# A change to a kernel

A Trainium2 kernel in Tile. Each change is traced through the code before it is run; then its result is given, and at the end why.

## The inputs

From the reference program:

~~~python
D_MODEL = 1024
BATCH = 1
SEQ = 512
DEPTH = 2
CHUNK = 64
Q_BLOCK = 128
N_HEADS = 4
HEAD_DIM = 128
BRANCH_W = N_HEADS * HEAD_DIM
RET_DK = HEAD_DIM
RET_DV = HEAD_DIM
GLA_DK = HEAD_DIM // 2
GLA_DV = HEAD_DIM
GLA_LOWRANK = 16
GLA_TAU = 16.0
FOX_D = HEAD_DIM
N_BRANCH = 3
D_FF = 2816
CONV_W = 3
ROPE_BASE = 10000.0
EPS = 1e-6
IN_SPLITS = (
    N_HEADS * RET_DK, N_HEADS * RET_DK, N_HEADS * RET_DV, N_HEADS * RET_DV,
    N_HEADS * GLA_DK, N_HEADS * GLA_DK, N_HEADS * GLA_DV, GLA_LOWRANK, N_HEADS * GLA_DV,
    N_HEADS * FOX_D, N_HEADS * FOX_D, N_HEADS * FOX_D, N_HEADS,
)
IN_W = sum(IN_SPLITS)
F32 = jnp.float32
N_MIXERS = 2
POOL_WINDOWS = (2, 4, 8, 16)
N_POOL_GROUPS = len(POOL_WINDOWS)
POOL_GROUP_DIM = D_MODEL // N_POOL_GROUPS
HEAD_DIM_2 = 64
N_HEADS_2 = D_MODEL // HEAD_DIM_2
D_ATTN = N_HEADS_2 * HEAD_DIM_2
ATTN_PATTERNS = ((128, 1), (512, 4), (2048, 16))
N_ATTN_GROUPS = len(ATTN_PATTERNS)
ROPE_THETA = 10000.0
NEG_INF = -1e30
def setup_inputs(seed=0):
    out = dict(first_inputs(seed))
    for name, value in second_inputs(seed + 1).items():
        if name != "x":
            out[name + "_2"] = value
    return out
def setup_inputs(seed=0):
    import zlib
    import numpy as np
    out = dict(_drawn_inputs(seed))
    spreads = {}
    factors = {'norm1_g': 4.917,
     'norm2_g': 5.738,
     'b_gla_a': 6.53,
     'b_fox_f': 6.911,
     'ret_norm_g': 8.0,
     'gla_norm_g': 8.0,
     'q_norm_g': 8.0,
     'k_norm_g': 8.0,
     'b_mg': 8.0,
     'b_conv': 8.0,
     'norm_mix_2': 8.0,
     'norm_ffn_2': 8.0,
     'pool_scale_2': 8.0,
     'attn_w_qkv_2': 3.392,
     'attn_w_out_2': 3.322}
    for name, (base, spread) in spreads.items():
        noise = np.random.default_rng([zlib.crc32(name.encode()), seed]).standard_normal(out[name].shape)
        drawn = base * np.exp(spread * noise) if base else spread * noise
        out[name] = jnp.asarray(drawn.astype(out[name].dtype))
    for name, factor in factors.items():
        out[name] = (out[name] * factor).astype(out[name].dtype)
    return out
~~~

## The kernel

This version passes the check below. Parts that the changes do not touch are left out, as marked.

~~~python
import math
from contextlib import ExitStack
import numpy as np
import concourse.bass as bass
import concourse.tile as tile
from concourse import mybir
from concourse.masks import make_identity
F32 = mybir.dt.float32
F32R = mybir.dt.float32r
AF = mybir.ActivationFunctionType
ALU = mybir.AluOpType
AX = mybir.AxisListType
# ... lines 13 to 18 left out
LA, LD = 2, 1
NG, NT = 31, 8
NADA = 16 + 4 * (8 + 12)
OFF_IN = dict(rq=0, rk=512, rv=1024, rg=1536, gq=2048, gk=2304, gv=2560, glr=3072, gg=3088, fq=3600, fk=4112, fv=4624, ff=5136)
_PL = dict(n1=8, n2=8, bada=48, retg=4, glag=1, qg=1, kg=1, bmg=24, bconv=22, wc0=22, wc1=22, wc2=22, bfox=1)
# ... lines 24 to 27 left out
        _PO[_k, _l] = _o
        _o += _n
for _k, _n in (("c", 8), ("nmix0", 8), ("nmix1", 8), ("nffn0", 8), ("nffn1", 8), ("nfin", 8), ("pscale", 8)):
    _PO[_k] = _o
# ... lines 32 to 38 stand in the diff
    f = np.float32
    i = np.arange(128)
    j = np.arange(512)
    cst = np.zeros((128, NCST), f)
    neg = f(-1e30)
    cst[:, 128:256] = np.where(i[None, :] >= i[:, None], f(0), neg)
    cst[:, 0:128] = cst[:, 256:384] = np.where(i[:, None] >= i[None, :], f(0), neg)
    cst[:, 384:512] = np.where((i[:, None] >= i[None, :]) & (i[:, None] % 4 == i[None, :] % 4), f(0), neg)
    cst[:, 512:640] = (i[:, None] > i[None, :]) & (i[:, None] // 64 == i[None, :] // 64)
    for n in range(2):
        cst[:, 640 + n] = i // 64 == n
    for r in range(4):
        cst[:, 642 + r] = i // 32 == r
        cst[:, 646 + r] = i % 4 == r
    cst[:, 650] = np.where((i // 32) % 2 == 0, 0.125, 0)
# ... lines 54 to 65 stand in the diff
        c, s = np.cos(ang).astype(f), np.sin(ang).astype(f)
        n = nrow // half
        C = np.concatenate([c] * n, 0)
        Sg = np.concatenate([s] * (n // 2) + [-s] * (n // 2), 0)
        return C, Sg
    C, Sg = rope_tab(64, 128)
    cr = np.concatenate([C, Sg], 1)
    half = 32
    inv = f(1.0) / (f(10000.0) ** (np.arange(0, 64, 2, dtype=f) / f(64)))
    ang = (np.arange(512, dtype=f)[None, :] * inv.astype(f)[:, None]).astype(f)
    c, s = np.cos(ang).astype(f), np.sin(ang).astype(f)
    C = np.concatenate([c] * 4, 0)
    Sg = np.concatenate([s, s, -s, -s], 0)
    perm = (4 * np.arange(128)[None, :] + np.arange(4)[:, None]).reshape(-1)
    cd2 = np.concatenate([C, Sg, C[:, perm], Sg[:, perm]], 1)
    cr2 = np.zeros((128, 8, 128), f)
# ... lines 82 to 84 left out
    for ib in range(4):
        for t in range(128):
            cr2[32 * ib + t // 4, 4 + ib, t] = 1
    return dict(cst=cst, cd=cd, cr=cr, cd2=cd2.astype(f), cr2=cr2.reshape(128, 1024))
def emit(tc, A, log, stop=None, dump=None):
    nc = tc.nc
    ctx = ExitStack()
    sb = ctx.enter_context(tc.tile_pool(name="sb", bufs=1))
# ... lines 93 to 95 left out
    def nm(p):
        uid[0] += 1
        return f"{p}_{uid[0]}"
    def g4(p, dt=F32, shape=(128, 1024)):
        return sb.tile(list(shape), dt, tag="g4", bufs=NG, name=nm(p))
    def t2(p, dt=F32):
        return sb.tile([128, 512], dt, tag="t2", bufs=NT, name=nm(p))
    def c16(p, dt=F32):
        return sb.tile([128, 16], dt, tag="c16", bufs=20, name=nm(p))
    def mmb():
        return pp.tile([128, 512], F32, tag="mm", bufs=5, name=nm("mm"))
    def sdb():
        return pp.tile([128, 512], F32, tag="sd", bufs=3, name=nm("sd"))
    V, ACT, PL, PE = nc.vector, nc.scalar, nc.gpsimd, nc.tensor
# ... lines 110 to 112 left out
    def dmp(name, ap):
        if dump is not None and name in dump:
            nc.sync.dma_start(dump[name], ap)
    par = sb.tile([128, NPAR], F32, name="par")
# ... lines 117 to 124 stand in the diff
    caus = cst[:, 0:128]
    ones = sb.tile([128, 2], F32, name="ones")
    mhalf = sb.tile([128, 16], F32, name="mhalf")
    nc.vector.memset(ones, 1.0)
    nc.vector.memset(mhalf, -0.5)
    one = ones[:, 0:1]
    def pc(key, l=None, i=0, n=1):
        o = _PO[key if l is None else (key, l)] + i
        return par[:, o:o + n]
# ... lines 134 to 140 stand in the diff
            t = g4("w")
            nc.sync.dma_start(t, wall[st["dma"]])
            stage[st["dma"]] = t
            st["dma"] += 1
    def w_hi(c):
        while st["hi"] <= min(c, NCH - 1):
            i = st["hi"]
            w_dma(i)
            his[i] = g4("wh", F32R)
            ACT.copy(his[i], stage[i])
            st["hi"] += 1
    def prep_to(c, eng=None):
# ... lines 153 to 159 stand in the diff
            st["prep"] += 1
    def take(spec):
        i = st["pos"]
        st["pos"] += 1
        log.append(spec)
        c, o = divmod(i, 8)
        prep_to(c + st["la"])
# ... lines 167 to 170 left out
    def tw(t, n=128):
        h, l, o = t
        return h[:, o:o + n], l[:, o:o + n]
    def cols(c0, n=128):
        return ((c0, n, 0),)
    def mm3(ps, t, x, start, stop):
        wh, wl = tw(t)
        xh, xl = x
        PE.matmul(ps, wh, xh, start=start, stop=False)
        PE.matmul(ps, wh, xl, start=False, stop=False)
        PE.matmul(ps, wl, xh, start=False, stop=stop)
# ... lines 182 to 188 left out
    def pump(n=2, ada=True):
        tick[0] += 1
        tick[1] = True
        k = 0
        while k < len(side) and n:
            try:
                r = next(side[k])
            except StopIteration:
                side.pop(k)
                continue
            k += 1
            if r is not False:
                n -= 1
        if ada and adaq:
            try:
                next(adaq[0])
            except StopIteration:
                adaq.pop(0)
        tick[1] = False
# ... lines 208 to 222 stand in the diff
        ps = [mmb() for _ in range(4)]
        kk = 8 // nt
        for k in range(8):
            ts = [take((name, idx, k * 128, c)) for c in cs]
            assert ts[0][0] is ts[-1][0]
            wh, wl = tw(ts[0], ncol)
            for tb in range(4):
                xh, xl = view(k, tb)
                PE.matmul(ps[tb][:, 0:ncol], xh, wh, start=k == 0, stop=False)
                PE.matmul(ps[tb][:, 0:ncol], xl, wh, start=False, stop=False)
# ... lines 233 to 238 left out
    def colsum(out, sq, c0, n):
        p = sdb()
        for i in range(n):
            PE.transpose(p[:, i * 128:(i + 1) * 128], sq[:, c0 + i * 128:c0 + (i + 1) * 128], ident)
        V.tensor_reduce(out, p[:, 0:n * 128].rearrange("p (a b) -> p a b", a=n), axis=AX.X, op=ALU.add)
# ... lines 244 to 246 left out
    def bcast(ps, r, n):
        for i in range(n):
            PE.transpose(ps[:, i * 128:(i + 1) * 128], r[:, i:i + 1].to_broadcast([128, 128]), ident)
# ... lines 250 to 284 left out
    def steps(g, n):
        for _ in range(n):
            next(g, None)
# ... lines 288 to 300 left out
    def upd_sq(upd):
        def f(m, ps):
            upd(m, ps, 0, 512)
            if m == 0:
                sqa["acc"] = sb.tile([128, 512], F32, tag="acc", bufs=1, name=nm("acc"))
# ... lines 306 to 309 left out
                PL.tensor_tensor(sqa["acc"], sqa["acc"], q, op=ALU.add)
        return f
    def boundary(name, idx, nk, k0, xs, upd, norm, cons):
        wt = {m: [take((name, idx, (k0 + k) * 128, cols(m * 128))) for k in range(nk)] for m in (6, 7)}
        pa = {6: mmb(), 7: mmb()}
        pb = {6: sdb(), 7: sdb()}
        sq = {}
        def half(m, ps, a, ka=0, kb=None):
            for k in range(ka, nk if kb is None else kb):
                xh, xl = xs[k]
                mm3(ps[m][:, 0:256], wt[m][k], (xh[:, a:a + 256], xl[:, a:a + 256]), k == 0, k == nk - 1)
        def fin(m, ps, a):
            upd(m, ps[m][:, 0:256], a, a + 256)
            sq[m, a] = t2("sqh")
            ACT.activation(sq[m, a][:, 0:256], x[m][:, a:a + 256], AF.Square)
        def tot(a):
            V.tensor_tensor(sqa["acc"][:, a:a + 256], sqa["acc"][:, a:a + 256], sq[6, a][:, 0:256], op=ALU.add)
            V.tensor_tensor(sqa["acc"][:, a:a + 256], sqa["acc"][:, a:a + 256], sq[7, a][:, 0:256], op=ALU.add)
        def sums(a):
            r = c16("rs")
            colsum(r[:, 0:2], sqa["acc"], a, 2)
            rstd_of(r[:, 0:2], 2, D)
            return r
        half(6, pa, 0)
        fin(6, pa, 0)
        half(7, pa, 0)
        fin(7, pa, 0)
        tot(0)
        c0 = st["pos"] // 8
        prep_to(c0 + 2)
        half(6, pb, 256)
        fin(6, pb, 256)
        ra = sums(0)
        prep_to(c0 + 3)
        half(7, pb, 256, 0, nk // 2)
        bA = sdb()
        bcast(bA, ra, 2)
        half(7, pb, 256, nk // 2)
        if norm is None:
            return bA, fin, tot, sums, pb
        Ac, Bc = norm()
        new_h()
        ng = norm_gen(0, 256, bA, Ac, Bc)
        steps(ng, 3)
        fin(7, pb, 256)
        xdone()
        steps(ng, 2)
        tot(256)
        steps(ng, 4)
        specs, evacs, view = cons
        ps = [mmb() for _ in range(4)]
        ct = {}
        def grp(k, a):
            for j in range(4):
                if a == 0:
                    ct[k, j] = take(specs(k, j))
                xh, xl = view(k, j, a)
                mm3(ps[j][:, a:a + 256], ct[k, j], (xh, xl), k == 0, k == 7)
        for k in range(4):
            grp(k, 0)
        rb = sums(256)
        for k in range(4, 7):
            grp(k, 0)
        bB = sdb()
        bcast(bB, rb, 2)
        ng = norm_gen(256, 512, bB, Ac, Bc)
        steps(ng, 9)
        grp(7, 0)
        for k in range(8):
            grp(k, 256)
        for j in range(4):
            evacs[j](ps[j])
        pump()
    hview = lambda k, j, a: (h[k][:, 0, a:a + 256], h[k][:, 1, a:a + 256])
    modc = {}
    cact = sb.tile([128, 8], F32, name="cact")
    def ada_gen():
# ... lines 387 to 394 left out
        def fin(l, g, acc):
            mc = modc[l][:, 4 * g:4 * g + 4]
            colsum(mc, acc, 0, 4)
            V.tensor_tensor(mc, mc, pc("bada", l, 4 * g, 4), op=ALU.add)
            done.add((l, g))
        late = None
        for n, (l, g) in enumerate(seq):
            if l not in modc:
                modc[l] = sb.tile([128, 48], F32, tag="modc", bufs=2, name=nm("modc"))
            acc = sb.tile([128, 512], F32, tag="adaacc", bufs=2, name=nm("adaacc"))
            for cc in range(4):
# ... lines 406 to 409 left out
                for j in range(2):
                    kk = 2 * cc + j
# ... lines 412 to 428 left out
    def mod_norm(l, which, gkey):
        def f():
            need_mod(l, range(6 * which, 6 * which + 4))
            ab = c16("ab")
# ... lines 433 to 448 left out
    def rope_evac(dst, C, Sg):
        def f(m, ps):
            a, b = t2("ra"), t2("rb")
# ... lines 452 to 454 left out
            PL.tensor_tensor(dst, a, b, op=ALU.add)
        return f
    hx = lambda: xs_of(h)
    def attention1(l, group1):
        F = Flags()
        rgs = [g4("rgs", shape=(128, 2, 512)) for _ in range(2)]
# ... lines 461 to 479 stand in the diff
        tview = lambda k, tb: (h[k][:, 0, tb * 128:(tb + 1) * 128], h[k][:, 1, tb * 128:(tb + 1) * 128])
        W = ("w_in", (l,))
        hg = c16("hg")
        V.tensor_scalar(hg[:, 0:4], pc("retg", l, 0, 4), 0.5, None, op0=ALU.mult)
        V.tensor_scalar(hg[:, 4:5], pc("glag", l), 0.5, None, op0=ALU.mult)
        V.tensor_scalar(hg[:, 5:6], pc("qg", l), 128 ** -0.5, None, op0=ALU.mult)
        hb = sb.tile([128, 24], F32, tag="hb", bufs=1, name=nm("hb"))
        V.tensor_scalar(hb, pc("bmg", l, 0, 24), 0.5, None, op0=ALU.mult)
        w2b = sb.tile([17, 256], F32, tag="w2b", bufs=1, name=nm("w2b"))
        nc.sync.dma_start(w2b, A["w2b"][l])
# ... lines 490 to 492 left out
        rv = [g4("rv", shape=(128, 2, 512)) for _ in range(2)]
# ... lines 494 to 506 left out
        def blk3(b4, b2):
            return [b4[:, 0:512], b4[:, 512:896], b2[:, 0:256], b4[:, 896:1024]]
        def scores3():
            p0, p1, p2 = sdb(), sdb(), sdb()
            return [p0[:, 0:512], p1[:, 0:384], p2[:, 0:256], p1[:, 384:512]]
        def norm_out(key, hd, po, gcol, sil):
# ... lines 513 to 523 left out
            pt = sdb()
            for tb in range(4):
                PE.transpose(pt[:, tb * 128:(tb + 1) * 128], o[:, tb * 128:(tb + 1) * 128], ident)
            V.scalar_tensor_tensor(q, pt, gcol, sil, op0=ALU.mult, op1=ALU.mult)
            t = g4("br", F32R, (128, 2, 512))
            split(t, q, PL)
            outs[key, hd] = t
            F.add((key, hd))
            yield
        def ret_gen(hd):
# ... lines 534 to 552 stand in the diff
        gl = {}
        misc = sb.tile([128, 4, 36], F32, tag="misc", bufs=1, name=nm("misc"))
        V.memset(misc, 1.0)
        gk = g4("gk", shape=(128, 4, 256))
        gv = [g4("gv", shape=(128, 2, 512)) for _ in range(2)]
        gq = g4("gq", shape=(128, 2, 512))
        def decay_gen():
            ps = sdb()
            for tb in range(4):
                PE.transpose(ps[0:36, tb * 128:(tb + 1) * 128], misc[:, tb], ident)
# ... lines 563 to 574 left out
            la = g4("la")
            for i in range(2):
                ACT.activation(e[:, i * 512:(i + 1) * 512], p[i], AF.Abs)
                ACT.activation(e[:, i * 512:(i + 1) * 512], e[:, i * 512:(i + 1) * 512], AF.Exp, scale=-1.0)
            for i in range(2):
                V.tensor_scalar(la[:, i * 512:(i + 1) * 512], p[i], 0.0, None, op0=ALU.min)
            yield
            ACT.activation(e, e, AF.Ln, bias=1.0)
            ACT.activation(fp[0], fp[0], AF.Ln, bias=1.0)
# ... lines 584 to 589 stand in the diff
            for hd in range(4):
                nc.scalar.dma_start(gl["cB"][hd // 2][:, hd % 2], scr[hd:hd + 1].to_broadcast([128, 512]))
            F.add("cum")
# ... lines 593 to 609 stand in the diff
            gl["S"] = {}
            for pr in range(2):
                pk = [sdb(), sdb()]
                for n in range(8):
                    r0 = 64 * (n % 2)
                    for hh in range(2):
                        hd = 2 * pr + hh
                        PE.matmul(pk[n % 2][64 * hh:64 * hh + 64, (n // 2) * 128:(n // 2) * 128 + 128],
                                  gk[r0:r0 + 64, n // 2, hd * 64:hd * 64 + 64],
# ... lines 619 to 627 left out
        def gla_gen(hd):
# ... lines 629 to 632 left out
            po = sdb()
# ... lines 634 to 648 left out
        for hd in range(4):
# ... lines 650 to 662 left out
        def gate_y(n, m, bx):
            th = t2("gt")
            def gate_evac(_, ps):
                ACT.activation(th, ps, AF.Tanh, scale=0.5, bias=hb[:, n * 8 + m:n * 8 + m + 1])
            prodF("w_mg", (l,), 0, 8, hs, gate_evac, c0=cols(n * 1024 + 128 * m))
            def y_evac(_, ps):
                if n == 0:
                    V.scalar_tensor_tensor(mix[m], th, 1.0, ps, op0=ALU.add, op1=ALU.mult)
                else:
                    V.scalar_tensor_tensor(th, th, 1.0, ps, op0=ALU.add, op1=ALU.mult)
                    if n == 1:
                        PL.tensor_tensor(mix[m], mix[m], th, op=ALU.add)
                    else:
# ... lines 676 to 682 stand in the diff
        mark(f"ret{l}")
        bx = bx_of("ret")
        for hd in range(4):
            dmp(f"ret{l}{hd}", outs["ret", hd].bitcast(F32))
        for m in range(8):
            gate_y(0, m, bx)
        fqk = [g4("fqk", shape=(128, 2, 512)) for _ in range(4)]
        fv = [g4("fv", shape=(128, 2, 512)) for _ in range(2)]
# ... lines 691 to 700 left out
        def fn_gen(i, raw, ss):
# ... lines 702 to 708 left out
            for hd in range(4):
                p = sdb()
                for tb in range(4):
                    PE.transpose(p[:, tb * 128:(tb + 1) * 128], raw[tb // 2][:, tb % 2, hd * 128:(hd + 1) * 128], ident)
                ACT.activation(fqk[hd][:, i], p, AF.Copy, scale=gcol)
# ... lines 714 to 716 left out
        for i, key in enumerate(("fq", "fk")):
            raw = [g4("fraw", shape=(128, 2, 512)) for _ in range(2)]
            prodT(*W, OFF_IN[key], 512, tview, fn_evac(i, raw, c16("fss")))
# ... lines 720 to 725 stand in the diff
                             cB.rearrange("p (a b) -> p a b", a=4), op=ALU.subtract)
            yield
            q, k = fqk[hd][:, 0], fqk[hd][:, 1]
            p0, p1, p3 = sdb(), sdb(), sdb()
            sc = [p1[:, 256:384], p1[:, 0:256], p0[:, 0:384], p3[:, 0:512]]
            for ib in (3, 2, 1, 0):
                PE.matmul(sc[ib], q[:, ib * 128:(ib + 1) * 128], k[:, 0:(ib + 1) * 128], start=True, stop=True)
            e4, e2 = g4("fe4"), t2("fe2")
            E = [e4[:, 896:1024], e2[:, 0:256], e4[:, 512:896], e4[:, 0:512]]
            mx, sm = c16("fm"), c16("fs")
# ... lines 736 to 747 left out
            T = scores3()
# ... lines 749 to 751 left out
            a4, a2 = g4("fa4"), t2("fa2")
            A3 = blk3(a4, a2)
# ... lines 754 to 759 left out
            po = sdb()
# ... lines 761 to 770 left out
        for hd in range(4):
            side.append(fox_gen(hd))
        bx = bx_of("gla")
        for hd in range(4):
# ... lines 775 to 777 left out
        bx = bx_of("fox")
        for hd in range(4):
# ... lines 780 to 785 left out
        ps = [mmb() for _ in range(4)]
# ... lines 787 to 796 left out
    def ffn(first, up_spec, evac_a, evac_b, down, upd, nxt):
        us = upd_sq(upd)
        for part in range(2):
# ... lines 800 to 829 left out
            name, idx = down
# ... lines 831 to 849 left out
    def ffn2(i, first):
        def evac_g(f, ps):
            s = t2("g")
            ACT.activation(s, ps, AF.Silu)
            return s
        return ffn(first, lambda w, f, k: (("ffn_w_gate_2", "ffn_w_up_2")[w], (i,), k * 128, cols(f * 128)), evac_g, None,
# ... lines 856 to 861 stand in the diff
            for j in range(2):
                t = g4("ada", shape=(128, 4, 256))
# ... lines 864 to 950 stand in the diff
    def pool_mixer(first):
        U = {}
        order = (6, 7, 4, 5, 2, 3, 0, 1)
        pt = {}
        F = Flags()
        def u_evac(m, ps):
            buf = g4("pu", shape=(128, 528))
            PL.memset(buf[:, 0:16], 0.0)
            ACT.copy(buf[:, 16:528], ps)
            side.append(win_gen(m, buf))
# ... lines 961 to 985 left out
        def z_evac(m, ps):
            z[m] = g4("z", F32R, (128, 2, 512))
            sc = pc("pscale", None, m)
            ACT.activation(z[m][:, 0], ps, AF.Copy, scale=sc)
            V.scalar_tensor_tensor(z[m][:, 1], ps, sc, z[m][:, 0].bitcast(F32), op0=ALU.mult, op1=ALU.subtract)
        def z_group(g):
            drain(lambda: 2 * g in F and 2 * g + 1 in F)
            px = xs_of([pt[2 * g], pt[2 * g + 1]])
            for j in range(2):
                ps = sdb()
                for k in range(2):
                    mm3(ps, take(("pool_w_group_2", (0, g), k * 128, cols(j * 128))), px[k], k == 0, k == 1)
                z_evac(2 * g + j, ps)
        us = upd_sq(upd_plain)
        def w_out(ps, ks):
            for k in ks:
                for j in range(4):
                    mm3(ps[j], take(("pool_w_out_2", (0,), k * 128, cols(128 * j))), (z[k][:, 0], z[k][:, 1]), k == 6, k == 1)
                pump()
# ... lines 1005 to 1014 stand in the diff
        z_group(1)
        w_out(ps, (4, 5))
        z_group(0)
# ... lines 1018 to 1022 left out
        for m in (4, 5):
            prodF("pool_w_out_2", (0,), m, 8, zx, us)
        return lambda cons, norm: boundary("pool_w_out_2", (0,), 8, 0, zx, upd_plain, norm, cons)
    def attn_mixer(first):
# ... lines 1027 to 1037 left out
        def rot(ps, j, dst=None):
# ... lines 1039 to 1052 left out
        def k_evac(j):
            def f(ps):
                kt[j] = g4("k2", shape=(128, 512))
# ... lines 1056 to 1058 left out
        nmx = sb.tile([128, 16, 4], F32, tag="nmx", bufs=1, name="nmx")
        den = sb.tile([128, 16, 4], F32, tag="den", bufs=1, name="den")
        oT = [g4("oT", shape=(128, 2, 512)) for _ in range(4)]
        oT = [oT[j // 2][:, j % 2] for j in range(8)]
        def scores_exp(j, u):
# ... lines 1064 to 1070 stand in the diff
                    PE.matmul(ps[ib // 2][:, o + lo:o + 256], q[:, ib * 128:(ib + 1) * 128],
                              k[:, (ib - 1) * 128 + lo:(ib + 1) * 128], start=True, stop=True)
                e = g4("e2")
                V.tensor_tensor(e[:, 128:512], ps[0][:, 128:512], cst[:, 0:384], op=ALU.add)
                V.tensor_tensor(e[:, 512:1024].rearrange("p (a b) -> p a b", a=2), ps[1].rearrange("p (a b) -> p a b", a=2),
                                cst[:, 128:384].unsqueeze(1).to_broadcast([128, 2, 256]), op=ALU.add)
                V.tensor_reduce(nmx[:, hd, 0:1], e[:, 128:256], axis=AX.X, op=ALU.max, negate=True)
                V.tensor_reduce(nmx[:, hd, 1:4], e[:, 256:1024].rearrange("p (a b) -> p a b", a=3), axis=AX.X, op=ALU.max, negate=True)
                for ib in range(4):
# ... lines 1080 to 1093 left out
        def pair_gen(j):
# ... lines 1095 to 1097 left out
            if j >= 3:
                pair = g4("pt2", shape=(128, 2, 512))
            for us_ in ((0,), (1,)) if j < 3 else ((0, 1),):
                e = {u: scores_exp(j, u) for u in us_}
                for u in us_:
                    F.add(("s", 2 * j + u))
                yield
# ... lines 1105 to 1111 stand in the diff
                        V.tensor_copy(pt[u][:, 512:1024], T[1])
                    else:
                        pt[u] = pair[:, u]
                        T = sdb()
                        for r in range(4):
                            PE.transpose(T[:, r * 128:(r + 1) * 128], e[u][:, r * 128:(r + 1) * 128], ident)
                        (ACT.copy if u else V.tensor_copy)(pt[u], T)
# ... lines 1119 to 1121 left out
            po = sdb()
# ... lines 1123 to 1141 left out
        def alpha_gen():
# ... lines 1143 to 1156 left out
            lg = c16("lg")
# ... lines 1158 to 1213 left out
        v1 = [g4("v1", shape=(128, 2, 512)) for _ in range(2)]
        v2 = [g4("v2", shape=(128, 2, 512)) for _ in range(2)]
        v3 = g4("v3", shape=(128, 4, 256))
        tview = lambda k, tb: (h[k][:, 0, tb * 128:(tb + 1) * 128], h[k][:, 1, tb * 128:(tb + 1) * 128])
        tpview = lambda k, tb: (hp[k][0][:, tb], hp[k][1][:, tb])
        for which, j in seq[4:]:
            f = (q_evac if which == 0 else k_evac)(j)
# ... lines 1221 to 1227 stand in the diff
        F.add("v2")
        prodT(*W, 2816, 256, tpview, lambda tb, ps: ACT.copy(v3[:, tb], ps))
        F.add("v3")
        drain(lambda: "alpha" in F)
        ot, pts, scaled = {}, {}, {}
        def scale_o(j):
            drain(lambda: ("o", j) in F)
            t = t2("os")
# ... lines 1236 to 1254 left out
        ps = [mmb() for _ in range(4)]
# ... lines 1256 to 1261 left out
        for j in range(8):
# ... lines 1263 to 1267 left out
            pump(2)
        for i in range(4):
            us(i, ps[i])
        ox = [ot[k] for k in range(8)]
        for m in (4, 5):
            prodF("attn_w_out_2", (0,), m, 8, ox, us)
        return lambda cons, norm: boundary("attn_w_out_2", (0,), 8, 0, ox, upd_plain, norm, cons)
    def plain_norm(key):
        return lambda: ((lambda k: pc(key, None, k)), None)
    def finish(bnd):
        bA, fin, tot, sums, pb = bnd(None, None)
        g = pc("nfin", None, 0, 8)
        def outp(k, a, b):
            t = t2("out")
            V.scalar_tensor_tensor(t[:, 0:256], x[k][:, a:a + 256], g[:, k:k + 1], b[:, 0:256], op0=ALU.mult, op1=ALU.mult)
            nc.sync.dma_start(A["out"][k * 128:(k + 1) * 128, a:a + 256], t[:, 0:256])
        fin(7, pb, 256)
        tot(256)
        rb = sums(256)
        for k in range(8):
            outp(k, 0, bA)
        bB = sdb()
        bcast(bB, rb, 2)
        for k in range(8):
            outp(k, 256, bB)
    def layers():
        bnd = None
        sqa["names"] = ["a0", "f0", "a1", "f1", "p", "g0", "at", "g1"]
        def after(norm):
            b = bnd
            return lambda cons: b(cons, norm)
        bnd = attention1(0, start_group)
        bnd = ffn1(0, after(mod_norm(0, 1, "n2")))
        bnd = attention1(1, after(mod_norm(1, 0, "n1")))
        bnd = ffn1(1, after(mod_norm(1, 1, "n2")))
        bnd = pool_mixer(after(plain_norm("nmix0")))
        bnd = ffn2(0, after(plain_norm("nffn0")))
        bnd = attn_mixer(after(plain_norm("nmix1")))
        bnd = ffn2(1, after(plain_norm("nffn1")))
# ... lines 1307 to 1317 left out
    for i, (name, idx, r0, ranges) in enumerate(log):
        w = inputs[name][idx]
        c, o = divmod(i, 8)
        for c0, n, dst in ranges:
# ... lines 1322 to 1328 left out
        for half in range(2):
# ... lines 1330 to 1362 left out
    put("pscale", I["pool_scale_2"][0])
    return par
def _build(stop=None, dump_shapes=None):
# ... lines 1366 to 1372 stand in the diff
    if dump_shapes is not None:
        dump = {k: nc.dram_tensor("dbg_" + k, s, F32, kind="ExternalOutput").ap() for k, s in dump_shapes.items()}
    log = []
    with tile.TileContext(nc) as tc:
        n = emit(tc, A, log, stop, dump)
    if stop is None:
# ... lines 1379 to 1394 left out
~~~

## The check

Each version is built for the chip and then run in the instruction-level simulator with its race detector on. The run must end, and the outputs must be finite and agree with the reference within bounds. A version can fail by a data race, a semaphore race, a deadlock, NaN or inf, wrong values, a read of memory that it has not written, or a refusal by the build. The simulator fills memory that was never written with NaN and refuses most reads of bytes that still belong to an earlier tile. Tile gives a tile its slot at its first write; tiles of one tag take their slots in the order in which the code first writes them, while other ready work may be reordered; a deadlock over slots is found when the kernel is built.

## Change 1, to the kernel above

~~~diff
--- before.py
+++ after.py
@@ -32,7 +32,7 @@
     _o += _n
 NPAR = _o
 _CO = dict(caus=0, prev=128, caus_=256, g2m=384, umat=512, cind=640, selm=642, selr=646, ma=650, mb=651, inv=652)
-NCST = 652 + 64
+NCST = 652 + 64 + 4
 class _Stop(Exception):
     pass
 def _shape_constants():
@@ -54,12 +54,14 @@
     cst[:, 651] = np.where((i // 32) % 2 == 1, 0.125, 0)
     for g, w in enumerate((2, 4, 8, 16)):
         cst[:, 652 + 16 * g:668 + 16 * g] = (f(w) / np.minimum(np.arange(16) + 1, w).astype(f))[None]
-    cd = np.zeros((128, 4, 512))
+    lg = [math.log1p(-2.0 ** (-5.0 - h)) for h in range(4)]
+    cd = np.zeros((128, 2, 4, 128))
     for h in range(4):
-        lg = math.log1p(-2.0 ** (-5.0 - h))
-        ok = (j[None, :] // 64) >= (i[:, None] // 64)
-        cd[:, h] = np.where(ok, np.exp(np.abs(j[None, :] - i[:, None]) * lg), 0) * 128 ** -0.5
-    cd = cd.reshape(128, 2048).astype(f)
+        ok = (i[None, :] // 64) >= (i[:, None] // 64)
+        cd[:, 0, h] = np.where(ok, np.exp(np.abs(i[None, :] - i[:, None]) * lg[h]), 0) * 128 ** -0.5
+        cd[:, 1, h] = np.exp(i * lg[h])[None]
+        cst[:, 716 + h] = np.exp((128 - i) * lg[h]) * 128 ** -0.5
+    cd = cd.reshape(128, 1024).astype(f)
     def rope_tab(half, nrow):
         inv = f(10000.0) ** (-np.arange(half, dtype=f) / f(half))
         ang = (np.arange(512, dtype=f)[None, :] * inv.astype(f)[:, None]).astype(f)
@@ -117,8 +119,6 @@
     cst = sb.tile([128, NCST], F32, name="cst")
     nc.sync.dma_start(par, A["par"])
     x = [sb.tile([128, 512], F32, name=f"x{k}") for k in range(8)]
-    for k in range(8):
-        nc.sync.dma_start(x[k], A["xT"][k * 128:(k + 1) * 128])
     ident = sb.tile([128, 128], F32, name="ident")
     make_identity(nc, ident)
     umat = cst[:, 512:640]
@@ -134,7 +134,7 @@
     wall = A["wall"]
     st = dict(dma=0, prep=0, pos=0)
     stage, prepped = {}, {}
-    st.update(hi=0, la=LA)
+    st.update(hi=0, la=LA, ha=1)
     his = {}
     def w_dma(c):
         while st["dma"] <= min(c, NCH - 1):
@@ -153,7 +153,7 @@
         while st["prep"] <= min(c, NCH - 1):
             i = st["prep"]
             w_dma(i + 1 + LD)
-            w_hi(i + 1)
+            w_hi(i + st["ha"])
             l = g4("wl", F32R)
             (eng or V).tensor_tensor(l, stage.pop(i), his[i].bitcast(F32), op=ALU.subtract)
             prepped[i] = (his.pop(i), l)
@@ -208,15 +208,14 @@
     def drain(flagfn):
         while not flagfn():
             pump(2, ada=False)
-    def prodF(name, idx, m, nk, xs, evac, k0=0, c0=None, rows=None, do_pump=True):
+    def prodF(name, idx, m, nk, xs, evac, k0=0, c0=None, ada=True):
         ps = mmb()
         tiles = []
         for k in range(nk):
             t = take((name, idx, (k0 + k) * 128, cols(m * 128) if c0 is None else c0))
             mm3(ps, t, xs[k], k == 0, k == nk - 1)
         evac(m, ps)
-        if do_pump:
-            pump()
+        pump(2, ada)
     def prodT(name, idx, c0, ncol, view, evac):
         cs = [cols(c0 + i) for i in range(0, ncol, 128)] if isinstance(c0, int) else c0
         nt = len(cs)
@@ -461,19 +460,17 @@
         rg = [rgs[i // 2][:, i % 2] for i in range(4)]
         qk = [g4("rqk", shape=(128, 2, 512)) for _ in range(4)]
         cR = g4("cR", shape=(128, 2, 512))
-        cD2 = [g4("cD", shape=(128, 2, 512)) for _ in range(2)]
+        cD = g4("cD", shape=(128, 2, 4, 128))
         def tables():
             nc.sync.dma_start(cR, A["cr"].rearrange("p (a b) -> p a b", a=2))
-            for i in range(2):
-                nc.sync.dma_start(cD2[i], A["cd"][:, i * 1024:(i + 1) * 1024].rearrange("p (a b) -> p a b", a=2))
+            nc.sync.dma_start(cD, A["cd"].rearrange("p (a b c) -> p a b c", a=2, b=4))
         if l == 0:
             st["late"] = tables
         else:
             tables()
-        cD = [cD2[i // 2][:, i % 2] for i in range(4)]
         ropes = {(i, j): rope_evac(qk[j][:, i], cR[:, 0], cR[:, 1]) for i in range(2) for j in range(4)}
         gcols = [cols(OFF_IN["rg"] + 128 * j) for j in range(4)] + [cols(OFF_IN["rq"] + 128 * j) for j in range(4)]
-        nfirst = 6 if l == 0 else 4
+        nfirst = 7 if l == 0 else 4
         group1((lambda k, j: ("w_in", (l,), k * 128, gcols[j]),
                 [silu2_evac(rg[j]) for j in range(4)] + [(lambda f: lambda ps: f(0, ps))(ropes[0, j]) for j in range(nfirst - 4)], hview))
         hs = hx()
@@ -534,19 +531,34 @@
             if hd == 1:
                 yield
             q, k = qk[hd][:, 0], qk[hd][:, 1]
-            sc = scores3()
-            a4, a2 = g4("ra4"), t2("ra2")
-            A3 = blk3(a4, a2)
-            for jb in range(4):
-                PE.matmul(sc[jb], k[:, jb * 128:(jb + 1) * 128], q[:, jb * 128:512], start=True, stop=True)
-            for jb in range(4):
-                V.tensor_tensor(A3[jb], sc[jb], cD[hd][:, 0:512 - 128 * jb], op=ALU.mult)
+            sc, sk = sdb(), sdb()
+            ak = g4("rak", shape=(128, 2, 512))
+            v4 = lambda t: t.rearrange("p (a b) -> p a b", a=4)
+            bl = lambda t, b: t[:, b * 128:(b + 1) * 128]
+            at, kw = ak[:, 0], ak[:, 1]
+            for b in range(4):
+                PE.matmul(bl(sc, b), bl(k, b), bl(q, b), start=True, stop=True)
+            for b in range(3):
+                PE.transpose(bl(sk, b), bl(k, b), ident)
+            V.tensor_tensor(v4(at), v4(sc), cD[:, 0, hd].unsqueeze(1).to_broadcast([128, 4, 128]), op=ALU.mult)
+            ACT.activation(kw[:, 0:384], sk[:, 0:384], AF.Copy, scale=cst[:, 716 + hd:717 + hd])
+            PL.tensor_tensor(v4(q), v4(q), cD[:, 1, hd].unsqueeze(1).to_broadcast([128, 4, 128]), op=ALU.mult)
+            yield
+            rvb = lambda b: rv[b // 2][:, b % 2, hd * 128:(hd + 1) * 128]
+            pk = sdb()
+            for b in range(3):
+                PE.matmul(bl(pk, b), bl(kw, b), rvb(b), start=True, stop=True)
+            R = t2("rR")
+            g = math.exp(128 * math.log1p(-2.0 ** (-5.0 - hd)))
+            ACT.copy(R[:, 0:128], pk[:, 0:128])
+            for b in (1, 2):
+                V.scalar_tensor_tensor(bl(R, b), bl(R, b - 1), g, bl(pk, b), op0=ALU.mult, op1=ALU.add)
             yield
             po = sdb()
-            for ib in range(4):
-                for jb in range(ib + 1):
-                    PE.matmul(po[:, ib * 128:(ib + 1) * 128], A3[jb][:, (ib - jb) * 128:(ib - jb + 1) * 128],
-                              rv[jb // 2][:, jb % 2, hd * 128:(hd + 1) * 128], start=jb == 0, stop=jb == ib)
+            for b in range(4):
+                PE.matmul(bl(po, b), bl(at, b), rvb(b), start=True, stop=b == 0)
+                if b:
+                    PE.matmul(bl(po, b), bl(q, b), bl(R, b - 1), start=False, stop=True)
             yield from norm_out("ret", hd, po, hg[:, hd:hd + 1], rg[hd])
         for hd in range(4):
             side.append(ret_gen(hd))
@@ -584,6 +596,7 @@
             PL.tensor_tensor(la, la, e, op=ALU.subtract)
             V.tensor_tensor_scan(fp[2], fp[1], fp[0], 0.0, op0=ALU.add, op1=ALU.subtract)
             yield
+            yield
             gl["cB"] = [g4("cB", shape=(128, 2, 512)) for _ in range(2)]
             scr = dr.tile([4, 512], F32, name=nm("scr"))
             nc.scalar.dma_start(scr, fp[2])
@@ -593,17 +606,18 @@
             p = [sdb(), sdb()]
             for tb in range(4):
                 PE.matmul(p[tb // 2][:, tb % 2 * 256:tb % 2 * 256 + 256], umat, la[:, tb * 256:(tb + 1) * 256], start=True, stop=True)
+            for i in range(2):
+                ACT.activation(e[:, i * 512:(i + 1) * 512], p[i], AF.Exp, scale=1.0 / 16)
+            gkf = gk.rearrange("p a b -> p (a b)")
+            PL.tensor_tensor(gkf, gkf, e, op=ALU.mult)
+            yield
             pa = sdb()
             for pr in range(2):
                 for tb in range(4):
                     PE.matmul(pa[:, pr * 8 + tb * 2:pr * 8 + tb * 2 + 2], la[:, tb * 256 + pr * 128:tb * 256 + pr * 128 + 128],
                               cst[:, 640:642], start=True, stop=True)
-            for i in range(2):
-                ACT.activation(e[:, i * 512:(i + 1) * 512], p[i], AF.Exp, scale=1.0 / 16)
             gl["a"] = c16("ga")
             ACT.activation(gl["a"], pa[:, 0:16], AF.Exp, scale=1.0 / 16)
-            gkf = gk.rearrange("p a b -> p (a b)")
-            PL.tensor_tensor(gkf, gkf, e, op=ALU.mult)
             yield
             while not F.old("gv"):
                 yield False
@@ -676,7 +690,7 @@
                         V.tensor_tensor(th, mix[m], th, op=ALU.add)
                         mixed[m] = g4("mx", F32R, (128, 2, 512))
                         split(mixed[m], th)
-            prodF("w_br", (l, n), m, 4, bx, y_evac)
+            prodF("w_br", (l, n), m, 4, bx, y_evac, ada=n == 0)
         def bx_of(key):
             drain(lambda: all((key, hd) in F for hd in range(4)))
             return xs_of([outs[key, hd] for hd in range(4)])
@@ -720,6 +734,8 @@
         def fox_gen(hd):
             while not F.old(("fn", 0), ("fn", 1), "cum", "fv"):
                 yield False
+            if hd == 1:
+                yield
             cB = gl["cB"][hd // 2][:, hd % 2]
             nD = t2("nD")
             PL.tensor_tensor(nD.rearrange("p (a b) -> p a b", a=4), caus.unsqueeze(1).to_broadcast([128, 4, 128]),
@@ -856,6 +872,9 @@
                    ("ffn_w_down_2", (i,)), upd_plain, None)
     def start_group(cons):
         ACT.activation(cact, pc("c", None, 0, 8), AF.Silu)
+        specs, evacs, view = cons
+        nj = len(evacs)
+        st["la"] = st["ha"] = 0
         at = {}
         def ada_dma(k):
             at[k] = []
@@ -864,87 +883,114 @@
                 nc.sync.dma_start(t, A["wada"][2 * k + j].rearrange("p (a b) -> p a b", a=4))
                 at[k].append(t)
         ada_dma(0)
-        w_dma(0)
+        for k in range(8):
+            nc.sync.dma_start(x[k], A["xT"][k * 128:(k + 1) * 128])
         ada_dma(1)
         w_dma(1)
         ada_dma(2)
+        w_dma(2)
+        ada_dma(3)
+        ada_dma(4)
         AB = c16("AB")
+        bpair = c16("bp")
+        V.tensor_copy(bpair.rearrange("p (k j) -> p j k", j=2), pc("bada", 0, 0, 16).rearrange("p (j k) -> p j k", j=2))
         ac = {}
-        def ada_ops(k, nd):
-            w = lambda kk: at[k][kk // 4][:, kk % 4]
+        def ada_mul(k, nd):
             b = [t[:, o:o + 256] for t in (g4("ab"), g4("ab")) for o in range(0, 1024, 256)]
-            a = b[-1]
-            ac[k] = a
             for i in range(8 - nd):
-                ACT.activation(b[i], w(nd + i), AF.Copy, scale=cact[:, nd + i:nd + i + 1])
+                ACT.activation(b[i], at[k][(nd + i) // 4][:, (nd + i) % 4], AF.Copy, scale=cact[:, nd + i:nd + i + 1])
             for i in range(1, 8 - nd):
                 PL.tensor_tensor(b[0], b[0], b[i], op=ALU.add)
-            yield
-            V.tensor_scalar(a, w(0), cact[:, 0:1], None, op0=ALU.mult)
+            ac[k] = (b[-1], b[0], nd)
+        def ada_sum(k):
+            a, b0, nd = ac[k]
+            V.tensor_scalar(a, at[k][0][:, 0], cact[:, 0:1], None, op0=ALU.mult)
+            yield
             for kk in range(1, nd):
-                V.scalar_tensor_tensor(a, w(kk), cact[:, kk:kk + 1], a, op0=ALU.mult, op1=ALU.add)
+                V.scalar_tensor_tensor(a, at[k][kk // 4][:, kk % 4], cact[:, kk:kk + 1], a, op0=ALU.mult, op1=ALU.add)
                 yield
-            yield
-            V.tensor_tensor(a, a, b[0], op=ALU.add)
-            yield
-        def ada_cols(k, g):
+            V.tensor_tensor(a, a, b0, op=ALU.add)
+            yield
+        def ada_cols(k, fill=iter(())):
             ab = AB[:, 2 * k:2 * k + 2]
-            steps(g, 2)
-            colsum(ab, ac.pop(k), 0, 2)
-            steps(g, 1)
+            p = sdb()
+            a = ac.pop(k)[0]
+            for i in range(2):
+                PE.transpose(p[:, i * 128:(i + 1) * 128], a[:, i * 128:(i + 1) * 128], ident)
+            V.tensor_reduce(ab, p[:, 0:256].rearrange("p (a b) -> p a b", a=2), axis=AX.X, op=ALU.add)
+            steps(fill, 1)
             V.tensor_tensor(ab, ab, bpair[:, 2 * k:2 * k + 2], op=ALU.add)
+            steps(fill, 1)
             V.tensor_scalar(ab[:, 1:2], ab[:, 1:2], 1.0, pc("n1", 0, k), op0=ALU.add, op1=ALU.mult)
-        bpair = c16("bp")
-        V.tensor_copy(bpair.rearrange("p (k j) -> p j k", j=2), pc("bada", 0, 0, 16).rearrange("p (j k) -> p j k", j=2))
-        acc = sb.tile([128, 512], F32, tag="acc", bufs=1, name=nm("acc"))
+            steps(fill, 1)
+        Ac, Bc = (lambda k: AB[:, 2 * k + 1:2 * k + 2]), (lambda k: AB[:, 2 * k:2 * k + 1])
+        def ada_pe(p, k, kks):
+            for kk in kks:
+                PE.matmul(p[0:1, 0:256], cact[:, kk:kk + 1], at[k][kk // 4][:, kk % 4], start=kk == 0, stop=kk == 7)
+        def ada_ab(p, k):
+            row = sb.tile([1, 256], F32, tag="row", bufs=1, name=nm("row"))
+            ACT.copy(row, p[0:1, 0:256])
+            p2 = sdb()
+            for i in range(2):
+                PE.matmul(p2[:, i:i + 1], row[:, i * 128:(i + 1) * 128], one[0:1], start=True, stop=True)
+            ab = AB[:, 2 * k:2 * k + 2]
+            V.tensor_tensor(ab, p2[:, 0:2], bpair[:, 2 * k:2 * k + 2], op=ALU.add)
+            V.tensor_scalar(ab[:, 1:2], ab[:, 1:2], 1.0, pc("n1", 0, k), op0=ALU.add, op1=ALU.mult)
+        p0 = sdb()
+        ada_pe(p0, 0, range(8))
+        acc = [sb.tile([128, 512], F32, tag="acc", bufs=1, name=nm("acc")), t2("acc2")]
         for k in range(8):
-            if k == 0:
-                ACT.activation(acc, x[k], AF.Square)
+            a, e = (acc[1], PL) if k < 4 else (acc[0], V)
+            if k % 4 == 0:
+                ACT.activation(a, x[k], AF.Square)
             else:
                 q = t2("sq")
                 ACT.activation(q, x[k], AF.Square)
-                V.tensor_tensor(acc, acc, q, op=ALU.add)
+                e.tensor_tensor(a, a, q, op=ALU.add)
+        V.tensor_tensor(acc[0], acc[0], acc[1], op=ALU.add)
         r = c16("rs")
-        colsum(r[:, 0:4], acc, 0, 4)
+        colsum(r[:, 0:4], acc[0], 0, 4)
         rstd_of(r[:, 0:4], 4, D)
-        steps(ada_ops(0, 6), 9)
-        pB = sdb()
-        bcast(pB, r, 4)
-        g1 = ada_ops(1, 3)
-        steps(g1, 1)
-        ada_cols(0, iter(()))
+        ada_ab(p0, 0)
+        p1 = sdb()
+        ada_pe(p1, 1, range(3))
+        prep_to(0)
+        pb = sdb()
+        bcast(pb, r, 4)
         new_h()
-        specs, evacs, view = cons
-        nj = len(evacs)
-        ps = [mmb() for _ in range(5)] + [sdb()]
-        Ac, Bc = (lambda k: AB[:, 2 * k + 1:2 * k + 2]), (lambda k: AB[:, 2 * k:2 * k + 1])
-        st["la"] = 0
-        def norm_s(k):
+        def norm_s(k, fill, pB):
             t = norm_t(k, 0, 512, pB, Ac)
             norm_h(k, 0, 512, t, Bc)
-            prep_to((k * nj + nj - 1) // 8, PL if k % 3 == 2 else V)
+            steps(fill, 9)
             norm_l(k, 0, 512, t, Bc)
-        norm_s(0)
-        steps(g1, 3)
+        norm_s(0, iter(()), pb)
+        pB = t2("rB")
+        ACT.copy(pB, pb)
+        ada_pe(p1, 1, range(3, 8))
+        ps = [mmb() for _ in range(5)] + [sdb() for _ in range(nj - 5)]
+        prep_to(1)
         for k in range(8):
-            if k + 3 < 8:
-                ada_dma(k + 3)
-            elif k == 5:
+            if 4 < k + 4 < 8:
+                ada_dma(k + 4)
+            if k == 4:
                 nc.sync.dma_start(cst, A["cst"])
                 st.pop("late", lambda: None)()
-            gn = ada_ops(k + 2, 3) if k < 6 else iter(())
-            steps(gn, 1)
+            sn = iter(())
+            if k < 6:
+                ada_mul(k + 2, 3)
+                sn = ada_sum(k + 2)
             ts = [take(specs(k, j)) for j in range(nj)]
             for j in range(nj):
-                if j == 2 and k < 7:
-                    steps(g1, 9)
-                    g1 = gn
-                    ada_cols(k + 1, g1)
-                    norm_s(k + 1)
+                if j == (k == 0) and k < 7:
+                    if k:
+                        ada_cols(k + 1, sn)
+                    norm_s(k + 1, sn, pB)
+                    if k < 6:
+                        prep_to(((k + 2) * nj + nj - 1) // 8)
                 mm3(ps[j], ts[j], (h[k][:, 0], h[k][:, 1]), k == 0, k == 7)
             if k >= 5:
                 prep_to((k + 1) * nj // 8 + k - 5)
-        st["la"] = LA
+        st["la"], st["ha"] = LA, 1
         for j in range(nj):
             evacs[j](ps[j])
         adaq.append(ada_gen())
@@ -1005,10 +1051,10 @@
         u = lambda m: prodF("pool_w_in_2", (0,), m, 8, hs, u_evac)
         u(2)
         u(3)
+        u(0)
+        u(1)
         z_group(3)
-        u(0)
         z_group(2)
-        u(1)
         pump()
         ps = [mmb() for _ in range(4)]
         w_out(ps, (6, 7))
@@ -1064,7 +1110,7 @@
             hd = 2 * j + u
             q, k = qt[j][:, u], kt[j]
             if j < 3:
-                ps = [sdb(), sdb()]
+                ps = [sdb(), mmb()]
                 for ib in range(4):
                     o = (ib % 2) * 256
                     lo = 128 if ib == 0 else 0
@@ -1105,7 +1151,7 @@
                 for u in us_:
                     if j < 3:
                         pt[u] = g4("pt")
-                        T = [sdb(), sdb()]
+                        T = [sdb(), mmb()]
                         for o in range(1, 8):
                             PE.transpose(T[o // 4][:, o % 4 * 128:o % 4 * 128 + 128], e[u][:, o * 128:(o + 1) * 128], ident)
                         ACT.copy(pt[u][:, 128:512], T[0][:, 128:512])
@@ -1221,7 +1267,6 @@
             prodF(*W, 0, 8, hs if j < 3 else hp, lambda m, ps: f(ps), c0=qkcols(which, j))
             if (which, j) == (0, 2):
                 F.add("go")
-            if (which, j) == (1, 2):
                 prodT(*W, [cols(2048 + 128 * i) for i in range(3)] + [()], 384, tview, lambda tb, ps: ACT.copy(v1[tb // 2][:, tb % 2, 0:384], ps))
                 F.add("v1")
         prodT(*W, [cols(2432 + 128 * i) for i in range(3)] + [()], 384, tpview, lambda tb, ps: ACT.copy(v2[tb // 2][:, tb % 2, 0:384], ps))
@@ -1366,7 +1411,7 @@
     import concourse.bacc as bacc
     nc = bacc.Bacc("TRN2", target_bir_lowering=False, num_devices=1)
     shapes = dict(wall=(NCH, 128, 1024), wada=(NADA, 128, 1024), par=(128, NPAR), xT=(D, S), w2b=(2, 17, 256),
-                  cst=(128, NCST), cd=(128, 2048), cr=(128, 1024), cd2=(128, 2048), cr2=(128, 1024))
+                  cst=(128, NCST), cd=(128, 1024), cr=(128, 1024), cd2=(128, 2048), cr2=(128, 1024))
     A = {k: nc.dram_tensor("in_" + k, s, F32, kind="ExternalInput").ap() for k, s in shapes.items()}
     A["out"] = nc.dram_tensor("out_0", (D, S), F32, kind="ExternalOutput").ap()
     dump = None
~~~

### Trace

1. The diff in order.
   - NCST goes 716 to 720. `cd` becomes (128,2,4,128), and `cst[:,716:720]` holds key decays.
   - The x loads move into start_group.
   - `ha` sets how far w_hi runs ahead. prodF takes `ada`.
   - `cD` becomes one g4 tile. nfirst is 7 for l==0.
   - ret_gen becomes a block recurrence (tags sd, g4 "rak", t2 "rR").
   - The decay generator gains yields and its evacuation order moves. gate_y passes `ada`. fox_gen gains a yield.
   - start_group is rewritten (AB, bpair, p0, p1, row, acc2, rB, ps, at).
   - pool_mixer reorders u(0), u(1).
   - scores_exp and T use one mmb each in place of an sdb. v1's prodT moves under (0,2). The `cd` dram shape is 1024.

2. Constants. Does 716+hd fit? The last index is 719, below 720. `cd` flattens to 2·4·128 = 1024, which matches the dram shape and the rearrange `a=2, b=4`. The sizes agree.

3. Retention algebra. For query i in block b and key j in block jb<b, the old table gives exp((128(b-jb)+i-j)·lg)·128^-0.5.
   - New: q is scaled by exp(i·lg) through `cD[:, 1, hd]`, and k by exp((128-j)·lg)·128^-0.5.
   - R_0 = pk_0 and R_b = g·R_{b-1} + pk_b with g = exp(128·lg).
   - For b=1, jb=0 the exponent is 128+i-j. For b=3, jb=0 it is 256+128+i-j. Both match.
   - Within a block the table is the old formula on 128 columns.
   - `sc` is laid out [key, query], and `cD[:,0,hd]` is masked by column block >= row block, as before.

4. Is q overwritten before `sc` reads it? The PL multiply follows the four matmuls in code, and Tile orders write after read. The multiply has SBUF operands only, so GpSimd touches no PSUM. kw columns 0:384 are written and three blocks are read. R blocks 0..2 are written, and `bl(R, b - 1)` reads blocks 0..2.

5. PSUM `po`: block b issues start=True, then for b>0 one start=False matmul into the same columns, before the next block's start. The Trainium skill's PSUM page says first_mm clears the bank's bits, not its data, so finished blocks keep their sums. Each pair is complete before the next clear.

6. The ret_gen sd tiles number two, then one, then one, against three before. No extra demand arises.

7. Weights: with ha=0, prep_to does w_dma(i+2), then w_hi(i), so his[i] exists before `his[i].bitcast(F32)` reads it. The late restoration to LA and 1 comes after the loop.

8. start_group, first part. `ada_pe(p0, 0, range(8))` accumulates a 1×256 row over eight cact columns, with start at kk=0 and stop at kk=7. `ada_ab(p0, 0)` copies it into `row`, spreads it to partitions through `one[0:1]`, adds bpair[:,0:2] and writes `AB[:, 0:2]`; the second op turns column 1 into (1+s)·n1. norm_s(0) reads AB columns 0 and 1, both written. x is loaded before the squares, and acc2 is folded into acc[0] before colsum.

9. PSUM slots there: p0, colsum's tile, p2, p1 and pb pass through three sd slots. pb's last read is `ACT.copy(pB, pb)`. Later ps takes five mm and nj-5 = 2 sd, so one sd is left for ada_cols. p0 and the colsum tile end before p1 and pb need slots. No cycle shows. The g4 total depends on left-out lines and cannot be formed.

10. Which call writes each pair of AB columns? Run the loop.
    - k=0: `ada_mul(2, 3)`, sn = ada_sum(2). The condition `j == (k == 0)` holds at j=1. `if k:` is false, so ada_cols is not called. norm_s(1, sn, pB) runs.
    - k=1: ada_mul(3), sn = ada_sum(3). At j=0, `ada_cols(2, sn)` pops ac[2] and writes AB[:,4:6]; norm_s(2) follows.
    - k=4: ada_cols(5) writes AB[:,10:12].
    - k=6: sn is empty, and ada_cols(7) writes AB[:,14:16]. k=7: none.
    So the loop writes pairs 2 to 7, and ada_ab(p0, 0) writes pair 0.

11. Who writes pair 1, AB[:,2:4]? p1 receives `ada_pe(p1, 1, range(3))` and `ada_pe(p1, 1, range(3, 8))`, which completes its sum, and then no line reads p1. The only ada_ab call is `ada_ab(p0, 0)`. The old code called `ada_cols(k + 1, g1)` at k=0; the new `if k:` skips it. The hunk is printed whole from `ada_dma(0)` to `adaq.append`, so no left-out line in the group can supply it.

12. What does norm_s(1) read? `Ac(1)` is AB[:,3:4] and `Bc(1)` is AB[:,2:3], passed to norm_t, norm_h and norm_l. AB is a c16 tile among 20 slots, taken near the start of the kernel and first written at ada_ab(p0, 0); bpair and `rs` are its visible earlier companions. Its slot has no earlier owner among the printed lines, so columns 2 and 3 hold the NaN fill. AB is already written in part, so nothing obliges Tile to reject the tile. norm_t's product is then NaN over all 128 partitions of x[1]'s normalised tile, h[1] is NaN, and the k=1 mm3 calls spread it to all seven outputs.

13. Remaining places. `[sdb(), mmb()]` in scores_exp is consumed within its own step; prodF's mmb is evacuated before pump, and a four-bank prodT leaves one. v1's prodT under (0,2) reads h, already written, and `take` logs the new order. The pool reorder delays z_group(3) only. The moved gla multiply still precedes its readers in code and waits on e. The `ada` flag changes only when ada_gen advances, and need_mod guards its values.

14. Forecast. The retention rewrite is consistent; the certain fault is AB[:,2:4], on every schedule. It should show as NaN in norm_t's result for k=1, on the way to all later values. The same event can be named a read of unwritten memory (G), but the fill makes it appear as non-finite data. A slot deadlock at the build remains possible but is not shown.

Verdict before the run: it produces NaN or inf (chance of passing: 3 in 100).

### Result

The version read memory that it had not written, or went out of bounds.

~~~text
RuntimeError: Attempt to read data for sbuf tensor AB_22_129 (id: 41) accessed memory that's uninitialized
~~~

## Trying a fix

Steps 10 to 12 found it: the tensor AB_22_129 (id: 41) in the message is the c16 tile "AB", and its unwritten columns are AB[:, 2:4], read by norm_s(1). The repair must evacuate the completed p1 through ada_ab(p1, 1) before the loop reads that pair.

~~~diff
--- before.py
+++ after.py
@@ -968,4 +968,5 @@
         ACT.copy(pB, pb)
         ada_pe(p1, 1, range(3, 8))
+        ada_ab(p1, 1)
         ps = [mmb() for _ in range(5)] + [sdb() for _ in range(nj - 5)]
         prep_to(1)
~~~

The added call writes both columns of pair 1 before norm_s(1), so all eight pairs have a writer. It needs one more sd tile: p1 and pb hold two slots and the third is free once the first p2 is read. The single "row" slot frees after its two matmuls. Two sd tiles in ps then leave one for ada_cols. A slot fault in left-out lines, or a later fault hidden by this one, remains possible. Chance of passing: 85 in 100.

The patched version passed the check.

The run confirms that the added line removes the failure and that the larger PSUM and "row" demand fits; the patched version was not run on a chip. The patch cures the fault: the finished sum in `p1` is now read and its pair computed. It undoes no part of the change. The same call after `prep_to(1)`, still ahead of the loop, would also precede `norm_s(1)`, but that place was not run.

## Why change 1 failed

The rule comes from the check as described and from the failed run: SBUF bytes that nothing has written may not be read by a vector instruction, and here the simulator stopped at the read itself. The kernel before the change kept to it because trip 0 called `ada_cols(k + 1, g1)`; no `if k:` stood before the call. The reading instruction is not named; the first op of `norm_t` for `k` = 1 is likely, since its body is left out.

The fault is real on a chip too (not run): the code would use whatever bytes lay there as scale and shift for one of eight blocks.

The trace in hindsight. The cause was reached, but the outcome was misnamed: the run stopped at the read, so no non-finite value was reported. Steps 10 and 11 decided it, and both hold.

Step 12 is false in "h[1] is NaN, and the k=1 mm3 calls spread it to all seven outputs": the run ended at the read of `AB`. Step 14 is false in "It should show as NaN in norm_t's result for k=1" and in "the fill makes it appear as non-finite data": the message is an uninitialized-memory error.

The failed run settles the slot doubt of steps 9 and 14 for that build, since the program reached the simulator. The patched version, with one more sd tile, also built and passed.

Step 13 is false in "The pool reorder delays z_group(3) only": `z_group(2)` stood before `u(1)` and now stands after it, so it is delayed too; this has no part in the failure. Step 12's reader `norm_t` and step 13's `need_mod` claim rest on left-out lines.

To carry over. When a software pipeline's prologue is rewritten and a guard skips the first trip's producer, list which index each producer call writes and check that every partial result, here `p1`, is read. Where an SBUF column that a vector instruction reads is never written, expect the simulator to refuse the read itself rather than let the fill flow on.
